# Two-layer sequence trunk with RWKV, HGRN and windowed attention streams

A Trainium2 kernel in Tile, and a series of changes to it. Each change is traced through the code, then its result is given.

For each of two layers the kernel normalises and projects 2304 tokens, runs three token mixers, and projects their gated outputs back with a residual. Large matmuls use hi/lo `F32R` splits accumulated in PSUM, and intermediate streams pass through DRAM scratch tiles. In `phase2` four generators (`rwkv`, `hgrn(0)`, `hgrn(1)`, `attn`) are interleaved at build time by a float clock: the one with the smallest `g[2]` has its clock raised by `g[1]` and emits code up to its next `yield`. `Hgrn` and `Attn` share the two PSUM slots of `wps`, while most other tiles have one or two slots per tag. Tile orders accesses through tracked dependencies, and the tiles of one tag get their slots in the order of the emitted code.

## The inputs

The reference program's inputs, by name, type and shape:

~~~text
x: float32 [1, 2048, 1024]
c: float32 [1, 1024]
ctx: float32 [1, 256, 1024]
c_ctx: float32 [1024]
mod_w: float32 [2, 1024, 3072]
mod_b: float32 [2, 3072]
norm_w: float32 [2, 1024]
w_in: float32 [2, 1024, 4096]
w_out: float32 [2, 1024, 1024]
rwkv_mu_prev: float32 [2, 1792]
rwkv_mu_next: float32 [2, 1792]
rwkv_w0: float32 [2, 2, 384]
rwkv_w2: float32 [2, 2, 64, 384]
rwkv_a0: float32 [2, 2, 384]
rwkv_a2: float32 [2, 2, 64, 384]
rwkv_k_k: float32 [2, 384]
rwkv_k_a: float32 [2, 384]
rwkv_r_k: float32 [2, 6, 64]
rwkv_gn_w: float32 [2, 384]
rwkv_gn_b: float32 [2, 384]
rwkv_vres_w1: float32 [1, 1024, 32]
rwkv_vres_w2: float32 [1, 32, 384]
rwkv_vres_b: float32 [1, 384]
hgrn_lb_logits: float32 [2, 2, 256]
hgrn_norm_w: float32 [2, 256]
attn_sink: float32 [2, 6]
final_norm_w: float32 [1024]
~~~

## The kernel

This version passes the check below. Parts that the changes do not touch are left out, as marked.

~~~python
from contextlib import ExitStack
import numpy as np
import concourse.bass as bass
import concourse.tile as tile
from concourse import mybir
from concourse._compat import with_exitstack
F32 = mybir.dt.float32
F32R = mybir.dt.float32r
BF16 = mybir.dt.bfloat16
I32 = mybir.dt.int32
AF = mybir.ActivationFunctionType
ALU = mybir.AluOpType
AX = mybir.AxisListType
PSUM = bass.MemoryType.PSUM
CFG = dict(lo=-300, xb=3, tm=4, pa=3, ch=1, pq=2, wps=2, ahead=100, he=90, ae=80, mo=1500, hd=1, wq=2, rb=3)
L = 2
D = 1024
KD = 8
TC = 256
TL = 2048
T = TC + TL
NT = T // 128
SWEEP = [[(256, 512), (768, 512), (0, 256)], [(1280, 512), (1792, 512)]]
BLK = 256
HALF_E = 0.6065306597126334
PCOL = {}
_n = 0
for _name, _w in [
    ("mup", 14), ("mun", 14), ("w0", 6), ("a0", 6), ("kk", 3), ("ka", 3), ("rk", 3),
    ("gnw", 3), ("gnb", 3), ("vb", 3), ("lb", 8), ("nw", 8), ("modb", 24), ("hnw", 2),
]:
    PCOL[_name] = (_n, _w)
    _n += _w
NPAR = _n
def W(ap, n):
    return ap[:, n:n + 1]
class Trunk:
    def __init__(self, ctx, tc, io, scr):
        self.ctx, self.tc, self.nc, self.io, self.scr = ctx, tc, tc.nc, io, scr
    def pool(self, ctx, name, bufs, side="left", psum=False):
        kw = {"space": PSUM} if psum else {}
        return ctx.enter_context(self.tc.tile_pool(name=name, bufs=bufs, side=side, reuse_waits="tile", **kw))
    def act(self, out, in_, func, bias=None, scale=None, accum=None):
        kw = {}
        if bias is not None:
            kw["bias"] = bias
        if scale is not None:
            kw["scale"] = scale
        if accum is not None:
            kw["accum_out"] = accum
        return self.nc.scalar.activation(out=out, in_=in_, func=func, **kw)
    def mm(self, out, lhsT, rhs, start=True, stop=True):
        return self.nc.tensor.matmul(out=out, lhsT=lhsT, rhs=rhs, start=start, stop=stop)
    def tr(self, out, in_):
        p = in_.shape[0]
        return self.nc.tensor.transpose(out, in_, self.ident[0:p, 0:p])
    def tt(self, out, a, b, op, eng=None):
        return (eng or self.nc.vector).tensor_tensor(out=out, in0=a, in1=b, op=op)
    def ts(self, out, a, s1, op0, s2=None, op1=None, eng=None):
        e = eng or self.nc.vector
        if op1 is None:
            return e.tensor_scalar(out=out, in0=a, scalar1=s1, scalar2=None, op0=op0)
        return e.tensor_scalar(out=out, in0=a, scalar1=s1, scalar2=s2, op0=op0, op1=op1)
    def stt(self, out, a, s, b, op0, op1, eng=None):
        return (eng or self.nc.vector).scalar_tensor_tensor(out=out, in0=a, scalar=s, in1=b, op0=op0, op1=op1)
    def setup(self):
        nc, io = self.nc, self.io
        cp = self.ctx.enter_context(self.tc.tile_pool(name="const", bufs=1))
        self.cp = cp
        self.ident = cp.tile([128, 128], F32, name="ident")
        nc.sync.dma_start(out=self.ident, in_=io["c_ident"])
        self.bones = cp.tile([128, 128], F32, name="bones")
        nc.sync.dma_start(out=self.bones, in_=io["c_bones"])
        self.par, self.der = [], []
        for l in range(L):
            p = cp.tile([128, NPAR], F32, name=f"par{l}")
            nc.sync.dma_start(out=p, in_=io["params"][l])
            self.par.append(p)
        cv = cp.tile([128, KD, 2], F32, name="cvec")
# ... lines 80 to 83 left out
        self.eps6 = cp.tile([128, 1], F32, name="eps6")
        nc.vector.memset(self.eps6, 1e-6)
        self.epsg = cp.tile([128, 1], F32, name="epsg")
        nc.vector.memset(self.epsg, 64e-5)
        self.mu0 = []
        for l in range(L):
            m = cp.tile([128, 14], F32, name=f"mu0_{l}")
# ... lines 91 to 94 left out
        mx = cp.tile([128, 4], F32, name="lbmx")
        self.tt(mx, lg[0], lg[1], ALU.max)
        e = cp.tile([128, 2, 4], F32, name="lbe")
# ... lines 98 to 100 left out
        sm = cp.tile([128, 4], F32, name="lbs")
# ... lines 102 to 106 left out
        for l in range(L):
            b = cp.tile([128, 4], F32, name=f"lb{l}")
# ... lines 109 to 113 left out
            c1 = cp.tile([128, 4], F32, name=f"lbc{l}")
            self.ts(c1, b, -1.0, ALU.mult, 1.0, ALU.add)
            c2 = cp.tile([128, 4], F32, name=f"lbn{l}")
# ... lines 117 to 121 left out
        for l in range(L):
            h = cp.tile([128, 18], F32, name=f"half{l}")
# ... lines 124 to 128 left out
    def P(self, l, name):
        o, w = PCOL[name]
        return self.par[l][:, o:o + w]
    def modulation(self, l, side="left"):
        nc, io = self.nc, self.io
        mc = self.cp.tile([128, KD, 2, 2], F32, name=f"modc{l}")
        self.modc[l] = mc
        with ExitStack() as ph:
            wp = self.pool(ph, f"mw{l}", 4, side)
            sp = self.pool(ph, f"ms{l}", 1, side)
            pp = self.pool(ph, f"mp{l}", 1, side, True)
            sil = sp.tile([128, KD, 32], F32, name="sil")
            nc.vector.memset(sil, 0.0)
            nc.vector.tensor_copy(sil[:, :, 0:2], self.sil)
            for g in range(2):
                nb = 4 - 2 * g
                ps = pp.tile([128, 512], F32, name="mps", tag=f"mps{g}")
                for kh in range(2):
                    ws = []
                    for b in range(nb):
                        w = wp.tile([128, 4, 512], F32, name="mw", tag="mw")
# ... lines 150 to 155 left out
                raw = sp.tile([128, 512], F32, name="raw", tag="raw")
                self.act(raw[0:n], ps[0:n], AF.Identity)
                if g == 0:
                    pt = pp.tile([128, 4, 128], F32, name="mpt", tag="mps1")
                    for m in range(4):
                        self.tr(pt[:, m], raw[:, 128 * m:128 * m + 128])
                    cols = sp.tile([128, 16, 2], F32, name="cols")
# ... lines 163 to 169 left out
                else:
                    mb = sp.tile([128, 1024], F32, name="mb")
                    nc.sync.dma_start(out=mb, in_=io["mod_b_gate"][l:l + 1, :].to_broadcast([128, 1024]))
                    for i in range(2):
                        for b in range(2):
                            pg = pp.tile([128, 512], F32, name="mpg", tag="mpg")
                            r = 32 * b + i
                            self.mm(pg, self.ident[0:64, r:r + 1].to_broadcast([64, 128]), raw[0:64])
                            gt = sp.tile([128, 512], F32, name="gt", tag="gt", bufs=2)
                            self.tt(gt, pg, mb[:, 512 * b:512 * b + 512], ALU.add)
                            nc.sync.dma_start(out=self.scr["gate"][l, i, :, 512 * b:512 * b + 512], in_=gt)
    def norm_block(self, l, src, t0, n):
        nc = self.nc
        hi = self.hp.tile([128, KD, n], F32R, name="hhi", tag="hhi")
        lo = self.hp.tile([128, KD, n], F32R, name="hlo", tag="hlo")
# ... lines 185 to 187 left out
        for i in range(n // 128):
            x = self.np.tile([128, D], F32, name="x", tag="x", bufs=CFG["xb"])
            nc.sync.dma_start(out=x, in_=src(t0 // 128 + i))
            st = self.np.tile([128, 2], F32, name="st", tag="st", bufs=4)
            sq = self.np.tile([128, D], BF16, name="sq", tag="hf", bufs=2)
# ... lines 193 to 197 left out
        for k in range(0, KD, 2):
            ps = self.pax.tile([128, 2, n], F32, name="pa", tag="pa")
            hf = self.np.tile([128, 2, n], F32, name="hf", tag="hf", bufs=2)
# ... lines 201 to 205 left out
            self.act(hi[:, k:k + 2], hf, AF.Identity)
            self.tt(lo[:, k:k + 2], hf, hi[:, k:k + 2].bitcast(F32), ALU.subtract, nc.gpsimd if k % 4 else None)
        return hi, lo
    def inproj_phase(self, l, src, prep, start=None):
        nc, io, S = self.nc, self.io, self.scr
# ... lines 211 to 216 left out
        with ExitStack() as ph:
# ... lines 218 to 220 left out
            self.pbp, sbp, kp = pool("pb", 1), pool("sb", 2), pool("keep", 1)
            self.tmp = pool("tm", CFG["tm"])
            self.pax = pool("pa", 2, psum=True)
            self.pin = pool("pi", 3, psum=True)
            keep = kp.tile([128, 14, 2], F32, name="keep")
            raw, spl = {}, {}
            seq = [(sw, j) for sw in range(2) for j in order]
            def load(n):
                if n < len(seq):
                    w = wrp.tile([128, KD, 128], F32, name="wraw", tag="wraw")
                    j = seq[n][1]
                    (nc.sync, nc.scalar, nc.gpsimd)[CFG["wq"]].dma_start(out=w, in_=io["vw1"][l - 1] if j == 32 else io["w_in"][l, j])
                    raw[n] = w
            def split(n):
                if n < len(seq):
                    w = raw.pop(n)
                    hi = wsp.tile([128, KD, 128], F32R, name="whi", tag="whi")
                    lo = wsp.tile([128, KD, 128], F32R, name="wlo", tag="wlo")
                    nc.gpsimd.tensor_copy(hi, w)
                    self.tt(lo, w, hi.bitcast(F32), ALU.subtract, nc.gpsimd)
                    spl[n] = (hi, lo)
            load(0)
            split(0)
# ... lines 244 to 246 left out
            for sw in range(2):
# ... lines 248 to 250 left out
                for pos, j in enumerate(order):
                    split(n + 1)
                    load(n + 2)
                    hi, lo = spl.pop(n)
                    n += 1
                    skip = last and j in free
                    shifted = j < 14
                    if shifted:
                        pb = self.pbp.tile([128, 1282], F32, name="pb", tag="pb")
# ... lines 260 to 265 left out
                    s = sbp.tile([128, 1280], F32, name="s", tag="s")
                    base = 0 if sw == 0 else (1279 if shifted else 1280)
                    for t0, bn in SWEEP[sw]:
                        if skip and t0 == 0:
                            continue
                        ps = self.pin.tile([128, 512], F32, name="ps", tag="ps")
                        for a in range(0, bn, BLK):
                            i = 0
                            hh, hl = h[t0 + a]
                            for k in range(KD):
                                for wt, ht in ((hi, hh), (lo, hh), (hi, hl)):
                                    self.mm(ps[:, a:a + BLK], wt[:, k, :], ht[:, k, :], i == 0, i == 23)
                                    i += 1
# ... lines 279 to 303 left out
                    if pos == 7:
                        prep.add((range(4), range(8, 3, -1))[sw])
                    for _ in range(CFG["pa"]):
                        with self.tc.high_priority(offset=CFG["lo"]):
                            prep.advance()
    def evac(self, l, j, o, p, off, n):
        if j in (16, 17, 18, 19):
            self.act(o, p, AF.Sigmoid)
            if l == 0:
                if off == 256 or off == 0 and not self.fopen:
                    self.fraw = self.pbp.tile([128, 1282], F32, name="pb", tag="pb")
                    self.fopen = True
                self.nc.vector.tensor_copy(self.fraw[:, off:off + n], p)
        elif j in (22, 23, 29, 30, 31):
            self.act(o, p, AF.Identity, scale=0.5)
        else:
            self.act(o, p, AF.Identity)
    fopen = False
    def silu_half(self, s2):
        for a in range(0, s2.shape[1], 512):
            v = s2[:, a:min(a + 512, s2.shape[1])]
            g = self.tmp.tile([128, 512], F32, name="t", tag="t")[:, 0:v.shape[1]]
            self.act(g, v, AF.Tanh)
            self.stt(v, g, 1.0, v, ALU.add, ALU.mult)
    def post(self, l, j, s, base, blks):
# ... lines 329 to 332 left out
        tmp = lambda n: self.tmp.tile([128, 512], F32, name="t", tag="t")[:, 0:n]
        pax = lambda n: self.pax.tile([128, 512], F32, name="pa", tag="pa")[:, 0:n]
# ... lines 335 to 425 left out
    def tokmajor(self, s, base, blks, name, i):
        nc = self.nc
        for t0, n in blks:
            ps = self.pax.tile([128, 512], F32, name="pa", tag="pa")
            o = self.tmp.tile([128, 512], F32, name="t", tag="t")
# ... lines 431 to 442 left out
class RwkvPrep:
    def __init__(self, t, l, ph):
# ... lines 445 to 447 left out
        self.p1 = t.pool(ph, f"ap1{l}", 1, "right")
        self.pp = t.pool(ph, f"aps{l}", 2, "right", True)
        self.pm = t.pool(ph, f"apm{l}", 1, "right", True)
        self.todo, self.done, self.cur = [], set(), None
        self.mask = st.tile([128, 2, 64], F32, name="amask")
        nc.sync.dma_start(out=self.mask, in_=io["c_amask"])
        self.scanm = st.tile([128, 768], F32, name="scanm")
        nc.sync.dma_start(out=self.scanm, in_=io["c_scan"])
        self.w2 = st.tile([128, 384], F32, name="w2")
        nc.sync.dma_start(out=self.w2, in_=io["w2"][l])
        self.a2 = st.tile([128, 384], F32, name="a2")
        nc.sync.dma_start(out=self.a2, in_=io["a2"][l])
        self.Pt = [st.tile([128, 12, 65], F32, name=f"P{z}") for z in range(2)]
        nc.vector.memset(self.Pt[0][:, :, 0:1], 1.0)
        nc.vector.memset(self.Pt[1][:, :, 64:65], 1.0)
        self.can = st.tile([128, 1024], F32, name="can")
        self.inv = st.tile([128, 1024], F32, name="inv")
        nc.gpsimd.memset(self.inv, 0.0)
        nc.gpsimd.memset(self.can, 0.0)
        self.XT = st.tile([128, 6, 4, 64], F32, name="XT")
        nc.gpsimd.memset(self.XT, 0.0)
    def ps(self, shape):
        return self.pp.tile(shape, F32, name="aps", tag="aps")
    def add(self, windows):
        self.todo += windows
    def advance(self):
        while True:
            if self.cur is None:
                if not self.todo:
                    return False
                self.w = self.todo.pop(0)
                self.cur = self.window(self.w)
            if next(self.cur, 1) != 1:
                return True
            self.done.add(self.w)
            self.cur = None
    def need(self, w):
        while w not in self.done:
            self.advance()
    def window(self, w):
# ... lines 488 to 491 left out
        T_ = lambda shape, n, bufs=1: self.p1.tile(shape, F32, name=n, tag=n, bufs=bufs)
# ... lines 493 to 496 left out
        def load():
            for n in ("r", "k", "kk"):
                if n == "r" and lowr:
                    continue
                d[n] = T_([128, 3, 256], "l" + n)
                nc.sync.dma_start(out=d[n], in_=S[n][:, :, t0:t0 + 256].rearrange("i p t -> p i t"))
        M = T_([128, 6, 4, 64], "M", 2)
        XT = self.XT
        v3 = lambda a: a.rearrange("p i (c s) -> p (i c) s", s=64)
        f3 = lambda a: a.rearrange("p (c s) -> p c s", s=64)
        for z in range(2):
            load()
            yield
            th, ta, kd = T_([128, 768], "th"), T_([128, 768], "ta"), T_([128, 768], "kd")
            P = self.Pt[z]
            rows = slice(64 * z, 64 * z + 64)
# ... lines 513 to 523 left out
            for p in range(3):
                t.act(kd[:, p * 256:(p + 1) * 256], ta[:, p * 256:(p + 1) * 256], AF.Identity, scale=W(half, 12 + p), bias=W(half, 15 + p))
            o = 1 - z
            t.act(P[:, :, o:o + 64], f3(th), AF.Exp)
            t.act(th, th, AF.Exp, scale=-1.0)
            yield
            t.stt(f3(ta), f3(ta), 1.0, v3(d["kk"]), ALU.add, ALU.mult)
            t.tt(f3(kd), f3(kd), v3(d["k"]), ALU.mult)
            kp = v3(d["kk"])
            t.tt(kp, kp, P[:, :, z:z + 64], ALU.mult)
            t.tt(ta, ta, th, ALU.mult)
            t.tt(kd, kd, th, ALU.mult)
            if lowr:
                rt = T_([128, 12, 64], "lr")
# ... lines 538 to 544 left out
            yield
            for f, src in enumerate((rt, kp) + ((f3(ta), f3(kd)) if z == 0 else (f3(kd), f3(ta)))):
                v = src.rearrange("p (i c) s -> p i c s", c=4)
                nc.sync.dma_start(out=S["KB"][z, 4 * w:4 * w + 4, :, :, 64 * f:64 * f + 64].rearrange("c p i s -> p i c s"), in_=v)
# ... lines 549 to 559 left out
            for g, b in enumerate((0, 1) if z == 0 else (1, 0)):
                q = 2 * z + g
                for hp in range(2):
                    rb = slice(64 * hp + 32 * b, 64 * hp + 32 * b + 32)
                    nc.sync.dma_start(out=Lx[q, 12 * hp:12 * hp + 12].rearrange("u s t -> s u t"),
                                      in_=M[rb, 3 * z:3 * z + 3, :, 32 * b:32 * b + 32].rearrange("s p c t -> s (p c) t"))
                dst = self.inv if z == 0 else self.can
                nc.sync.dma_start(out=dst[32 * q:32 * q + 24, :], in_=Lx[q].rearrange("u s t -> u (s t)"))
# ... lines 568 to 586 left out
        for q in range(4):
# ... lines 588 to 592 left out
            for hp in range(2):
                rb = slice(64 * hp + 32 * b, 64 * hp + 32 * b + 32)
                nc.sync.dma_start(out=XT[rb, 3 * z:3 * z + 3, :, 32 * b:32 * b + 32].rearrange("s p c t -> s (p c) t"),
                                  in_=Dx[q, 12 * hp:12 * hp + 12].rearrange("u r c -> r u c"))
                if g == 0:
                    nc.sync.dma_start(out=daT[rb], in_=Dx[4 + z, 12 * hp:12 * hp + 12].rearrange("u r c -> r u c"))
        yield
        G = self.pm.tile([128, 12, 32], F32, name="apm", tag="apm")
# ... lines 601 to 610 left out
        O = self.pm.tile([128, 12, 32], F32, name="apm", tag="apm")
# ... lines 612 to 624 left out
class RwkvSeq:
    def __init__(self, t, l, ph, prepd):
# ... lines 627 to 629 left out
        self.p2 = t.pool(ph, f"rp2{l}", 2)
        self.pp = t.pool(ph, f"rps{l}", CFG["ch"], psum=True)
        self.pq = t.pool(ph, f"rpq{l}", CFG["pq"], psum=True)
        self.mask = st.tile([128, 3, 64], F32, name="rmask")
        nc.sync.dma_start(out=self.mask, in_=io["c_rmask"])
        self.KZ = [st.tile([128, 2, 3, 2, 128], F32, name=f"KZ{i}") for i in range(2)]
# ... lines 636 to 639 left out
        self.ld, self.pr = {}, {}
        self.ahead = CFG["ahead"]
    def T_(self, shape, n, bufs=2):
        return self.p2.tile(shape, F32, name=n, tag=n, bufs=bufs)
    def chunk(self, z, s):
        return s if z == 0 else (3 - s if s < 4 else 39 - s)
    def load(self, s):
        if s >= 36:
            return
        nc, S = self.nc, self.t.scr
        KZ = self.KZ[s % 2]
        BK = self.T_([128, 2, 3, 128], "BKs")
        XT, UV = self.T_([128, 2, 3, 64], "XTs"), self.T_([128, 2, 3, 128], "UVs")
        for z in range(2):
            c = self.chunk(z, s)
            self.prepd.need(c // 4)
            nc.sync.dma_start(out=BK[:, z], in_=S["KB"][z, c, :, :, 128:256])
            for hp in range(2):
                r = slice(64 * hp, 64 * hp + 64)
                nc.sync.dma_start(out=KZ[r, z, :, hp], in_=S["KB"][z, c, r, :, 0:128])
            nc.sync.dma_start(out=XT[:, z], in_=S["XD"][z, c])
            nc.sync.dma_start(out=UV[64 * (1 - z):64 * (1 - z) + 64, z], in_=S["vtok"][64 * c:64 * c + 64, :].rearrange("t (p c) -> t p c", c=128))
        self.ld[s] = (BK, KZ, XT, UV)
    def prep(self, s):
# ... lines 664 to 666 left out
        BK, KZ, XT, UV = self.ld[s]
        W_ = lambda shape: self.pq.tile(shape, F32, name="pq", tag="pq")
        AM, LK = self.T_([128, 2, 3, 2, 64], "AM"), self.T_([128, 3, 2, 64], "LK", 1)
# ... lines 670 to 698 left out
    def step(self, s):
        t, nc, l = self.t, self.nc, self.l
        BK, KZ, XT, UV = self.ld.pop(s)
        AM, bkt, lk = self.pr.pop(s)
        S0 = self.S0
        hi = lambda: t.tc.high_priority(offset=self.ahead)
        half = (slice(0, 64), slice(64, 128))
        units = [(z, p, hp, half[hp]) for z in range(2) for p in range(3) for hp in range(2)]
        B_ = lambda n: self.pp.tile([128, 2, 3, 64], F32, name=n, tag="R")
        with hi():
            R = B_("R")
# ... lines 710 to 714 left out
        with hi():
            U = B_("U")
# ... lines 717 to 721 left out
        yield
        with hi():
            Sn = B_("Sn")
            for z, p, hp, r in units:
# ... lines 726 to 731 left out
        if s >= 4 or l < L - 1:
            ys = self.T_([128, 2, 3, 64], "ys", 1)
            Y = self.pq.tile([128, 2, 3, 64], F32, name="pq", tag="pq")
            for z, p, hp, r in units:
                t.mm(Y[r, z, p], S0[r, z, p], KZ[r, z, p, hp, 0:64], True, False)
                t.mm(Y[r, z, p], UV[:, z, p, r], AM[:, z, p, hp], False, True)
            t.act(ys, Y, AF.Identity)
            for z in range(2):
                c = self.chunk(z, s)
                nc.sync.dma_start(out=t.scr["yr"][z, c], in_=ys[:, z])
        yield
class Hgrn:
    def __init__(self, t, l, ph):
        self.t, self.l, self.nc = t, l, t.nc
        tc, nc, io = t.tc, t.nc, t.io
        st = t.pool(ph, f"hst{l}", 1)
        self.p = t.pool(ph, f"hp2{l}", 2)
        self.scanm = st.tile([128, 512], F32, name="hscan")
        nc.sync.dma_start(out=self.scanm, in_=io["c_scan2"])
        self.lm = st.tile([128, 2, 7, 32], I32, name="lm")
        nc.sync.dma_start(out=self.lm, in_=io["c_lmask"].bitcast(I32))
        zero = lambda shape, n: (lambda a: (nc.gpsimd.memset(a, 0.0), a)[1])(st.tile(shape, F32, name=n))
        self.att = [zero([128, 8, 128], f"hatt{z}") for z in range(2)]
        self.qz = [zero([128, 4, 2, 128], f"hqz{z}") for z in range(2)]
        self.Qz = [[zero([128, 4, 2, 64], f"hQz{z}{j}") for j in range(2)] for z in range(2)]
        self.S = [self.p.tile([128, 3, 2, 64], F32, name=f"hS{z}", tag=f"hS{z}") for z in range(2)]
        for a in self.S:
            nc.vector.memset(a[:, 2], 0.0)
        self.nQ = [0, 0]
    def window(self, z, s):
        t, nc, l, S = self.t, self.nc, self.l, self.t.scr
        w = s if z == 0 or s == 0 else 9 - s
        t0 = 256 * w
        outp = w > 0 or l < L - 1
        T_ = lambda shape, n, bufs=1: self.p.tile(shape, F32, name=n, tag=n, bufs=bufs)
        P_ = lambda shape: t.wps.tile(shape, F32, name="wps", tag="wps")
        half = (slice(0, 64), slice(64, 128))
        cm = lambda a: a.rearrange("i p t -> p i t")
        k, g, b = T_([128, 2, 256], f"hk{z}", CFG["hd"]), T_([128, 2, 256], f"hg{z}", CFG["hd"]), T_([128, 2, 256], f"hb{z}")
        nc.sync.dma_start(out=k, in_=cm(S["hk"][z, :, :, t0:t0 + 256]))
        nc.sync.dma_start(out=g, in_=cm(S["hg"][z, :, :, t0:t0 + 256]))
        vt = T_([128, 2, 256], f"hvt{z}")
        nc.sync.dma_start(out=vt, in_=S["itok"][t0:t0 + 256, 0:256].rearrange("(c p) v -> p c v", p=128))
        qz = self.qz[z]
        if outp:
            for hp in range(2):
                for i in range(2):
                    nc.sync.dma_start(out=qz[half[hp], 2 * i:2 * i + 2, hp], in_=S["hq"][i, half[hp], t0:t0 + 256].rearrange("p (c t) -> p c t", t=128))
        yield
        fl = lambda a: a.rearrange("p i t -> p (i t)")
        u4 = lambda a: a.rearrange("p i (c s) -> p (i c) s", s=128)
        if z == 0:
            nc.vector.tensor_tensor_scan(out=fl(b), data0=self.scanm, data1=fl(g), initial=0.0, op0=ALU.mult, op1=ALU.add)
        else:
            nc.vector.tensor_tensor_scan(out=fl(b)[:, ::-1], data0=self.scanm, data1=fl(g)[:, ::-1], initial=0.0, op0=ALU.mult, op1=ALU.add)
        last = 127 if z == 0 else 0
        bl = u4(b)[:, :, last:last + 1]
        kd = T_([128, 2, 256], f"hkd{z}")
        t.tt(u4(kd), bl.to_broadcast([128, 4, 128]), u4(b), ALU.subtract, nc.gpsimd)
        t.act(kd, kd, AF.Exp)
        t.tt(kd, kd, k, ALU.mult)
        dec = T_([128, 4, 1], "hdec", 2)
        t.act(dec, bl, AF.Exp)
        yield
        ps = P_([128, 4, 128])
        for u in range(4):
            t.tr(ps[:, u], u4(kd)[:, u])
        kt = T_([128, 4, 128], "hkt")
        t.act(kt, ps, AF.Identity)
        ps = P_([128, 4, 64])
        for i in range(2):
            for c in range(2):
                for hp in range(2):
                    t.mm(ps[half[hp], 2 * i + c], kt[:, 2 * i + c, half[hp]], vt[:, c, 128 * i + 64 * hp:128 * i + 64 * hp + 64])
        kv = T_([128, 4, 64], "hkv")
        t.act(kv, ps, AF.Identity)
        prev = self.S[z]
        st = self.S[z] = self.p.tile([128, 3, 2, 64], F32, name=f"hS{z}", tag=f"hS{z}")
        nc.gpsimd.tensor_copy(st[:, 0], prev[:, 2])
        for n in range(2):
            c = n if z == 0 else 1 - n
            for i in range(2):
                t.stt(st[:, n + 1, i], st[:, n, i], dec[:, 2 * i + c], kv[:, 2 * i + c], ALU.mult, ALU.add)
        yield
        if not outp:
            return
# ... lines 818 to 823 left out
        sec = 1 - z
        def products(lhs, rhs, lv, out):
            ps = P_([128, 4, 2, 32])
            for u in range(4):
                for e in range(2):
                    t.mm(ps[half[e], u], lhs[:, u, half[e]], rhs(u, e))
            for e in range(2):
                o = out(half[e], slice(64 * e, 64 * e + 64))
                m, d = self.lm[half[e], z:z + 1, lv].to_broadcast([64, 8, 32]), ps[half[e]].rearrange("p u x t -> p (u x) t")
                if len(o.shape) == 4:
                    m, d = (a.rearrange("p u (m h) -> p u m h", h=o.shape[3]) for a in (m, d))
                nc.vector.copy_predicated(o, m, d)
        two = lambda a: a.rearrange("p u (m x) -> p u m x", x=2)
        qx = lambda x: (lambda u, e: two(qz[:, u, :, 64 * e:64 * e + 64])[:, :, :, x])
        ax = lambda x: (lambda r, c: two(att[r, :, c])[:, :, :, x])
        products(u4(k), qx(z), 6, ax(z))
        f = T_([128, 2, 256], f"hE{z}", 2)
        t.act(two(f)[:, :, :, z], two(g)[:, :, :, sec], AF.Exp)
        t.tt(two(f)[:, :, :, z], two(f)[:, :, :, z], two(k)[:, :, :, z], ALU.mult)
        nc.gpsimd.tensor_copy(two(f)[:, :, :, sec], two(k)[:, :, :, sec])
        products(u4(f), qx(sec), 5, ax(sec))
        yield
        for lv, h in enumerate((64, 32, 16, 8, 4, 2)):
            E, Qz = T_([128, 2, 256], f"hE{z}", 2), self.Qz[z][self.nQ[z] % 2]
            self.nQ[z] += 1
            bx, ex, kx = (a.rearrange("p i (m x h) -> p (i m) x h", x=2, h=h) for a in (b, E, k))
            nm = 512 // (2 * h)
            ref = bx[:, :, z, (h - 1 if z == 0 else 0):(h if z == 0 else 1)].to_broadcast([128, nm, h])
            t.tt(ex[:, :, z], ref, bx[:, :, z], ALU.subtract, nc.gpsimd)
            t.tt(ex[:, :, sec], bx[:, :, sec], ref, ALU.subtract, nc.gpsimd)
            t.act(E, E, AF.Exp)
            t.tt(ex[:, :, z], ex[:, :, z], kx[:, :, z], ALU.mult)
            qh = lambda a: a.rearrange("p u (m x h) -> p u m x h", x=2, h=h)[:, :, :, sec]
            for hp in range(2):
                r = half[hp]
                t.tt(Qz[r, :, hp].rearrange("p u (m h) -> p u m h", h=h), qh(u4(E)[r]), qh(qz[r, :, hp]), ALU.mult)
            if h == 64:
                ps = P_([128, 2, 2, 64])
                for u in range(4):
                    t.mm(ps[half[u % 2], u // 2], u4(E)[:, u, half[z]], Qz[:, u])
                for x in range(2):
                    t.act(att[half[z], :, half[sec]].rearrange("p (i c x) t -> p c i x t", i=2, c=2)[:, x], ps[half[x]], AF.Identity)
            else:
                products(u4(E), lambda u, e: Qz[:, u, :, 32 * e:32 * e + 32], lv - 1, lambda r, c: qh(att[r, :, c]))
            yield
        Y = P_([128, 4, 128])
        for i in range(2):
            for c in range(2):
                u = 2 * i + c
                for hp in range(2):
                    r = half[hp]
                    t.mm(Y[r, u], st[r, c if z == 0 else 1 - c, i], u4(qb)[r, u], True, False)
                    t.mm(Y[r, u], vt[:, c, 128 * i + 64 * hp:128 * i + 64 * hp + 64], att[:, 2 * u + hp], False, True)
        ys = qb
        t.act(u4(ys), Y, AF.Identity)
        nc.sync.dma_start(out=S["yh"][z, w], in_=ys)
        yield
class Attn:
    def __init__(self, t, l, ph):
        self.t, self.l, self.nc = t, l, t.nc
        tc, nc, io, S = t.tc, t.nc, t.io, t.scr
        st = t.pool(ph, f"cst{l}", 1, "right")
        self.pp = t.pool(ph, f"cps{l}", 1, "right", True)
        self.p = t.pool(ph, f"cp2{l}", 2, "right")
        self.khi = st.tile([128, 2, T], F32R, name="khi")
        self.klo = st.tile([128, 2, T], F32R, name="klo")
        self.mk = st.tile([128, 3, 128], BF16, name="band")
        mf = self.p.tile([128, 3, 128], F32, name="bandf", bufs=1)
# ... lines 892 to 894 left out
        self.V = st.tile([128, NT, 128], F32, name="aV")
        nc.sync.dma_start(out=self.V, in_=S["itok"][:, 256:384].rearrange("(n p) v -> p n v", p=128))
        self.sink = st.tile([128, 6], F32, name="sink")
        nc.sync.dma_start(out=self.sink, in_=io["sink"][l:l + 1, :].to_broadcast([128, 6]))
        self.nsink = st.tile([128, 6], F32, name="nsink")
        t.ts(self.nsink, self.sink, -1.0, ALU.mult)
        self.ones = st.tile([128, 64], F32, name="ones64")
        nc.vector.memset(self.ones, 1.0)
        self.st = {}
    def T_(self, shape, nm, dt=F32, bufs=None):
        return self.p.tile(shape, dt, name=nm, tag=nm, bufs=bufs)
    def keyblock(self):
        nc, t = self.nc, self.t
        a = 256 * self.nk
        self.nk += 1
        c = slice(a, a + 256)
        k = self.p.tile([128, 2, 256], F32, name="kraw", tag="kraw")
        for hp in range(2):
            nc.sync.dma_start(out=k[64 * hp:64 * hp + 64], in_=t.scr["ak"][:, c].rearrange("(g p) t -> p g t", g=2))
        nc.gpsimd.tensor_copy(self.khi[:, :, c], k)
        t.tt(self.klo[:, :, c], k, self.khi[:, :, c].bitcast(F32), ALU.subtract, nc.gpsimd)
    def keys(self, n):
        return [0, 1] + ([m for m in (n - 1, n, n + 1) if 2 <= m < NT] if n >= 2 else [])
    def load(self, n):
        nc, S, t = self.nc, self.t.scr, self.t
        c = slice(128 * n, 128 * n + 128)
        q = self.T_([128, 6, 128], "aq", bufs=1)
        for hp in range(2):
            nc.sync.dma_start(out=q[64 * hp:64 * hp + 64], in_=S["aq"][:, :, c].rearrange("i (x p) t -> p (i x) t", x=2))
        qs = self.T_([128, 6, 128], "aqs", F32R)
        nc.gpsimd.tensor_copy(qs, q)
        t.tt(qs[64:128], q[64:128], qs[64:128].bitcast(F32), ALU.subtract, nc.gpsimd)
        sg = self.T_([128, 3, 128], "asg", bufs=3)
        nc.sync.dma_start(out=sg, in_=S["sga"][:, :, c].rearrange("i p t -> p i t"))
        self.st[n] = dict(qs=qs, sg=sg, nmx=self.T_([128, 6], "nmx"), sums=self.T_([128, 6, 2], "sums"))
    def scores(self, n, i):
        t, nc = self.t, self.nc
# ... lines 932 to 935 left out
        c = self.pp.tile([128, 2, 256], F32, name="sc", tag="sc")
        s = self.pp.tile([128, 2, 512], F32, name="sl", tag="sl") if nl else None
        for x in range(2):
            h = 2 * i + x
            g = h // 3
            t.mm(c[:, x], qs[:, h], self.khi[:, g, 0:256], True, False)
            t.mm(c[:, x], qs[:, h], self.klo[:, g, 0:256], False, True)
            if nl:
                a, e = 128 * loc[0], 128 * loc[-1] + 128
                o = s[:, x, 0:e - a]
                t.mm(o, qs[:, h], self.khi[:, g, a:e], True, False)
                ends = [(j, m - n) for j, m in enumerate(loc) if m != n]
                t.mm(o, qs[:, h], self.klo[:, g, a:e], False, False)
# ... lines 949 to 965 left out
    def apply(self, n, i, pr):
        t, nc = self.t, self.nc
        P_ = lambda shape: t.wps.tile(shape, F32, name="wps", tag="wps")
# ... lines 969 to 988 left out
        O = P_([128, 128])
# ... lines 990 to 995 left out
    def final(self, n):
# ... lines 997 to 1006 left out
        Rb = t.wps.tile([128, 3, 128], F32, name="wps", tag="wps")
# ... lines 1008 to 1013 left out
    def stream(self, blocks):
        units = [(n, i) for n in blocks for i in range(3)]
        prob = {}
        for u in range(len(units) + 1):
            if u < len(units):
                n, i = units[u]
                if i == 0:
                    while self.nk < 9 and 2 * self.nk <= n + 3:
                        self.keyblock()
                    if u == 0:
                        self.load(n)
                    if u + 3 < len(units):
                        self.load(units[u + 3][0])
                self.scores(n, i)
                prob[u] = self.st[n]["pr"]
                yield
            if u > 0:
                n, i = units[u - 1]
                yield from self.apply(n, i, prob.pop(u - 1))
                if i == 2:
                    yield from self.final(n)
def phase2(t, l, prep, pctx):
    nc = t.nc
    with ExitStack() as ph:
        t.wps = t.pool(ph, f"wps{l}", CFG["wps"], psum=True)
        rw, hg = RwkvSeq(t, l, ph, prep), Hgrn(t, l, ph)
        def hgrn(z):
            for s in range(9):
                yield from hg.window(z, s)
        def rwkv():
            for s in range(36):
                a, b = rw.step(s), rw.prep(s + 1)
                for g in (a, b, b, a, b, b, a, b, b, a):
                    next(g, None)
                    yield
                rw.load(s + 2)
        def attn():
            while prep.advance():
                yield
            pctx.close()
            with ExitStack() as ac:
                at = Attn(t, l, ac)
                yield from at.stream(list(range(0 if l == 0 else 2, NT)))
        left = 17 * len(prep.todo) + 8
        streams = [[rwkv(), 36 * 10, 0.0, 1.0], [hgrn(0), 9 * 10, 0.0, CFG["he"] / 100], [hgrn(1), 9 * 10, 0.01, CFG["he"] / 100],
                   [attn(), left + 48 * 6, 0.0, CFG["ae"] / 100]]
        for s in range(2):
            rw.load(s)
        for _ in rw.prep(0):
            pass
        live = [[a, (e - b) / n, b] for a, n, b, e in streams]
        while live:
            g = min(live, key=lambda v: v[2])
            g[2] += g[1]
            if next(g[0], 1) == 1:
                live.remove(g)
class Readout:
    def __init__(self, t, l, ph):
        self.t, self.l, self.nc = t, l, t.nc
        nc, io = t.nc, t.io
        self.p = t.pool(ph, f"op{l}", 1, "right")
        ow = t.pool(ph, f"ow{l}", 1, "right")
        st = t.pool(ph, f"ost{l}", 1, "right")
        self.po = t.pool(ph, f"opo{l}", 3, "right", True)
        self.pa = t.pool(ph, f"opa{l}", 2, "right", True)
        self.whi = st.tile([128, KD, D], F32R, name="wohi")
        self.wlo = st.tile([128, KD, D], F32R, name="wolo")
        for k in range(KD):
            w = ow.tile([128, D], F32, name="wo", tag="wo")
# ... lines 1083 to 1085 left out
        self.cen = st.tile([128, 128], F32, name="cen")
        t.stt(self.cen, t.bones, -1.0 / 64, t.ident, ALU.mult, ALU.add)
        self.gate = None
        if l == L - 1:
            self.fnw = ow.tile([128, D], F32, name="fnw", tag="wo")
            nc.sync.dma_start(out=self.fnw, in_=io["fnw"].to_broadcast([128, D]))
    def T_(self, shape, n, bufs=1, dt=F32):
        return self.p.tile(shape, dt, name=n, tag=n, bufs=bufs)
    def outputs(self, w):
        t, nc, l, S = self.t, self.nc, self.l, self.t.scr
        tk = slice(256 * w, 256 * w + 256)
        P_ = lambda: self.pa.tile([128, 2, 256], F32, name="ops", tag="ops")
        def load(src, n, shape, bufs=1):
            a = self.T_(shape, n, bufs)
            nc.sync.dma_start(out=a, in_=src)
            return a
# ... lines 1102 to 1106 left out
        Y, SQ = self.T_([128, 5, 256], "oY"), self.T_([128, 5, 256], "oSQ")
        hi, lo = self.T_([128, KD, 256], "ohi", 2, F32R), self.T_([128, KD, 256], "olo", 2, F32R)
        t.tt(y0, y0, y1, ALU.add, nc.gpsimd)
        t.tt(Y[:, 3:5], h0, h1, ALU.add, nc.gpsimd)
# ... lines 1111 to 1141 left out
        for a, b, y in ((5, 8, yav), (0, 5, nt(Y))):
            t.act(nt(hi[:, a:b]), y, AF.Identity)
            t.tt(nt(lo[:, a:b]), y, nt(hi[:, a:b]).bitcast(F32), ALU.subtract, nc.gpsimd)
        return hi, lo
    def project(self, w, hi, lo, src, dst):
        t, nc, l = self.t, self.nc, self.l
# ... lines 1148 to 1153 left out
        for m in range(2):
# ... lines 1155 to 1157 left out
            for e in range(2):
                d = slice(512 * e, 512 * e + 512)
                ps = self.po.tile([128, 512], F32, name="opo", tag="opo")
                a = 0
                for k in range(KD):
                    for yt, wt in ((hi, self.whi), (lo, self.whi), (hi, self.wlo)):
                        t.mm(ps, yt[:, k, c], wt[:, k, d], a == 0, a == 23)
                        a += 1
# ... lines 1166 to 1176 left out
def readout(t, l, src, dst):
    with ExitStack() as ph:
        o = Readout(t, l, ph)
        order = ([0] if l < L - 1 else []) + [4, 5, 3, 6, 2, 7, 1, 8]
        y = o.outputs(order[0])
        for n, w in enumerate(order):
            nxt = o.outputs(order[n + 1]) if n + 1 < len(order) else None
            o.project(w, *y, src, dst)
            y = nxt
SCRATCH = dict(
# ... lines 1187 to 1191 left out
def trunk_kernel(tc, io, out):
    nc = tc.nc
    with ExitStack() as ctx:
        dp = ctx.enter_context(tc.tile_pool(name="scratch", bufs=1, space=bass.MemoryType.DRAM))
        scr = {n: dp.tile(list(s), F32, name="scr_" + n) for n, s in SCRATCH.items()}
        t = Trunk(ctx, tc, io, scr)
        t.setup()
        t.vw2 = t.cp.tile([32, 384], F32, name="vw2")
        nc.sync.dma_start(out=t.vw2, in_=io["vw2"])
        t.vbh = t.cp.tile([128, 3], F32, name="vbh")
        t.ts(t.vbh, t.P(1, "vb"), 0.5, ALU.mult)
        t.pc = t.cp.tile([128, 2, 3, 36], F32, name="pc")
        xs = lambda i: scr["xs"][128 * i:128 * i + 128]
        x0 = lambda i: io["ctx"][128 * i:128 * i + 128] if i < 2 else io["x"][128 * i - TC:128 * i - TC + 128]
        res = lambda i: out[128 * i - TC:128 * i - TC + 128]
        for l in range(L):
            src, dst = (x0, xs) if l == 0 else (xs, res)
            if l == 0:
                t.modulation(0)
                with tc.high_priority(offset=-CFG["mo"]):
                    t.modulation(1, "right")
            pctx = ctx.enter_context(ExitStack())
            prep = RwkvPrep(t, l, pctx)
            t.inproj_phase(l, src, prep)
            phase2(t, l, prep, pctx)
            readout(t, l, src, dst)
# ... lines 1218 to 1258 left out
def layout(x, c, ctx, c_ctx, mod_w, mod_b, norm_w, w_in, w_out,
           rwkv_mu_prev, rwkv_mu_next, rwkv_w0, rwkv_w2, rwkv_a0, rwkv_a2,
           rwkv_k_k, rwkv_k_a, rwkv_r_k, rwkv_gn_w, rwkv_gn_b,
           rwkv_vres_w1, rwkv_vres_w2, rwkv_vres_b,
           hgrn_lb_logits, hgrn_norm_w, attn_sink, final_norm_w):
    o = {"x": x[0], "ctx": ctx[0]}
    o["cvec"] = np.stack([np.asarray(c)[0].reshape(8, 128), np.asarray(c_ctx).reshape(8, 128)], -1).transpose(1, 0, 2)
    o["mod_w"] = np.asarray(mod_w).reshape(2, 8, 128, 6, 512).transpose(0, 3, 2, 1, 4)
    o["mod_b_gate"] = mod_b[:, 2048:]
    o["w_in"] = np.asarray(w_in).reshape(2, 8, 128, 32, 128).transpose(0, 3, 2, 1, 4)
    o["w_out"] = np.asarray(w_out).reshape(2, 8, 128, 1024).transpose(0, 2, 1, 3)
    v = np.zeros((1, 1024, 128), np.float32)
    v[:, :, :32] = rwkv_vres_w1
    o["vw1"] = v.reshape(1, 8, 128, 128).transpose(0, 2, 1, 3)
    o["vw2"] = rwkv_vres_w2[0]
    o["w2"], o["a2"] = np.asarray(rwkv_w2).reshape(2, 128, 384), np.asarray(rwkv_a2).reshape(2, 128, 384)
    lb = np.asarray(hgrn_lb_logits).reshape(2, 2, 2, 128).transpose(1, 0, 2, 3).reshape(1, 8, 128)
    lb = np.broadcast_to(lb, (2, 8, 128))
    vb = np.concatenate([np.zeros((1, 384), np.float32), np.asarray(rwkv_vres_b)], 0)
    cols = [np.asarray(a).reshape(2, -1, 128) for a in (
        rwkv_mu_prev, rwkv_mu_next, rwkv_w0, rwkv_a0, rwkv_k_k, rwkv_k_a, rwkv_r_k, rwkv_gn_w, rwkv_gn_b, vb, lb,
        norm_w, mod_b, hgrn_norm_w)]
    o["params"] = np.concatenate(cols, 1).transpose(0, 2, 1)
    o["sink"] = attn_sink
    o["fnw"] = np.asarray(final_norm_w).reshape(1, 1024)
    o.update(constants())
    return {k: np.ascontiguousarray(a, np.float32) for k, a in o.items()}
def kernel(**inputs):
    import concourse.bacc as bacc
    from concourse.bass_utils import run_bass_kernel_spmd
    nc = bacc.Bacc("TRN2", target_bir_lowering=False, num_devices=1)
    arrays = {f"in_{k}_dram": a for k, a in layout(**inputs).items()}
    io = {k[3:-5]: nc.dram_tensor(k, a.shape, F32, kind="ExternalInput").ap() for k, a in arrays.items()}
    out = nc.dram_tensor("out_0_dram", (TL, D), F32, kind="ExternalOutput").ap()
    with tile.TileContext(nc) as tc:
        trunk_kernel(tc, io, out)
    r = run_bass_kernel_spmd(nc, [arrays], core_ids=[0])
    return np.asarray(r.results[0]["out_0_dram"]).reshape(1, TL, D)
~~~

## The check

Each version is built for the chip and then run in the instruction-level simulator with its race detector on. The run must end, and the outputs must be finite and agree with the reference within bounds. A version can fail by a data race (a PSUM bank conflict among them), a semaphore race, a deadlock, NaN or inf, wrong values, a read of memory that it has not written, or a refusal by the build. The simulator fills memory that was never written with NaN and refuses most reads of bytes that still belong to an earlier tile. Tile gives a tile its slot at its first write; tiles of one tag take their slots in the order in which the code first writes them, while other ready work may be reordered; a deadlock over slots is found when the kernel is built.

## Change 1, to the kernel above

~~~diff
--- before.py
+++ after.py
@@ -753,11 +753,11 @@
         zero = lambda shape, n: (lambda a: (nc.gpsimd.memset(a, 0.0), a)[1])(st.tile(shape, F32, name=n))
         self.att = [zero([128, 8, 128], f"hatt{z}") for z in range(2)]
         self.qz = [zero([128, 4, 2, 128], f"hqz{z}") for z in range(2)]
-        self.Qz = [[zero([128, 4, 2, 64], f"hQz{z}{j}") for j in range(2)] for z in range(2)]
+        self.Qz = [zero([128, 4, 2, 64], f"hQz{j}") for j in range(2)]
         self.S = [self.p.tile([128, 3, 2, 64], F32, name=f"hS{z}", tag=f"hS{z}") for z in range(2)]
         for a in self.S:
             nc.vector.memset(a[:, 2], 0.0)
-        self.nQ = [0, 0]
+        self.nQ = 0
     def window(self, z, s):
         t, nc, l, S = self.t, self.nc, self.l, self.t.scr
         w = s if z == 0 or s == 0 else 9 - s
@@ -786,7 +786,7 @@
             nc.vector.tensor_tensor_scan(out=fl(b)[:, ::-1], data0=self.scanm, data1=fl(g)[:, ::-1], initial=0.0, op0=ALU.mult, op1=ALU.add)
         last = 127 if z == 0 else 0
         bl = u4(b)[:, :, last:last + 1]
-        kd = T_([128, 2, 256], f"hkd{z}")
+        kd = T_([128, 2, 256], "hkd")
         t.tt(u4(kd), bl.to_broadcast([128, 4, 128]), u4(b), ALU.subtract, nc.gpsimd)
         t.act(kd, kd, AF.Exp)
         t.tt(kd, kd, k, ALU.mult)
@@ -844,8 +844,8 @@
         products(u4(f), qx(sec), 5, ax(sec))
         yield
         for lv, h in enumerate((64, 32, 16, 8, 4, 2)):
-            E, Qz = T_([128, 2, 256], f"hE{z}", 2), self.Qz[z][self.nQ[z] % 2]
-            self.nQ[z] += 1
+            E, Qz = T_([128, 2, 256], "hE", 2), self.Qz[self.nQ % 2]
+            self.nQ += 1
             bx, ex, kx = (a.rearrange("p i (m x h) -> p (i m) x h", x=2, h=h) for a in (b, E, k))
             nm = 512 // (2 * h)
             ref = bx[:, :, z, (h - 1 if z == 0 else 0):(h if z == 0 else 1)].to_broadcast([128, nm, h])
~~~

The change makes both directions of `Hgrn` share one pair of zeroed `Qz` buffers under a single counter, one `hkd` tag, and one two-slot `hE` tag for the level loop. Two things are to be checked: whether a `kd` held across a `yield` can always free its only slot for the other direction, and whether each level's matmuls read their own direction's `Qz`, with zeros in the unwritten halves.

`kd` is written in a window's second call and read by `t.tr(ps[:, u], u4(kd)[:, u])` in its third. The window's printed lines yield eleven times, six of them in the level loop, and layer 0 outputs every window, so window 8 writes `kd` in call 89 and transposes in call 90, counting from 0. The clocks at call 89 are 0.89 and 0.89011: direction 0 takes the only `hkd` slot and direction 1 waits. At call 90 both clocks should read 0.9. Above 0.5, each float addition rounds 0.9/90 up by 5 and 0.89/90 down by 31 units of 2**-59. The sums are 0.9000000000000006 and 0.8999999999999979, so `min` runs direction 1 first.

Its `ps` thus precedes direction 0's in `wps`. It needs direction 1's `kd`, which waits for direction 0's `kd`. That is freed only by direction 0's transposes, whose `ps` must come later. The circle is closed.

`Qz` is harmless. Both directions write only the blocks `Qz[r, :, hp]`, so the zeros survive, and each level's matmuls are in the call that writes it.

Verdict: it deadlocks.

Result: the version deadlocked.

~~~text
DeadlockException: Deadlock detected!
Tile wo_24697 (needed by I-24698, InstDMACopy from kernel.py::1083) is waiting for a slot of tag 'wo' (without tag= or offset=, a tile's tag is its name) of pool 'ow0' (bufs=1); all of that tag's slots are held by wo_24693.
Tile or_24803 (needed by I-24804, InstDMACopy from kernel.py::1100) is waiting for a slot of tag 'or' (without tag= or offset=, a tile's tag is its name) of pool 'op0' (bufs=1); all of that tag's slots are held by or_24731.
Tile ok_24805 (needed by I-24806, InstDMACopy from kernel.py::1100) is waiting for a slot of tag 'ok' (without tag= or offset=, a tile's tag is its name) of pool 'op0' (bufs=1); all of that tag's slots are held by ok_24774.
[cut]
~~~

## Change 2, to the kernel above

~~~diff
--- before.py
+++ after.py
@@ -12,7 +12,7 @@
 ALU = mybir.AluOpType
 AX = mybir.AxisListType
 PSUM = bass.MemoryType.PSUM
-CFG = dict(lo=-300, xb=3, tm=4, pa=3, ch=1, pq=2, wps=2, ahead=100, he=90, ae=80, mo=1500, hd=1, wq=2, rb=3)
+CFG = dict(lo=-300, xb=3, tm=4, pa=3, ch=1, pq=2, wps=2, ahead=100, he=92, ae=94, mo=1500, hd=1, wq=2, rb=3)
 L = 2
 D = 1024
 KD = 8
@@ -786,7 +786,7 @@
             nc.vector.tensor_tensor_scan(out=fl(b)[:, ::-1], data0=self.scanm, data1=fl(g)[:, ::-1], initial=0.0, op0=ALU.mult, op1=ALU.add)
         last = 127 if z == 0 else 0
         bl = u4(b)[:, :, last:last + 1]
-        kd = T_([128, 2, 256], f"hkd{z}")
+        kd = T_([128, 2, 256], "hkd")
         t.tt(u4(kd), bl.to_broadcast([128, 4, 128]), u4(b), ALU.subtract, nc.gpsimd)
         t.act(kd, kd, AF.Exp)
         t.tt(kd, kd, k, ALU.mult)
@@ -1290,7 +1290,7 @@
     arrays = {f"in_{k}_dram": a for k, a in layout(**inputs).items()}
     io = {k[3:-5]: nc.dram_tensor(k, a.shape, F32, kind="ExternalInput").ap() for k, a in arrays.items()}
     out = nc.dram_tensor("out_0_dram", (TL, D), F32, kind="ExternalOutput").ap()
-    with tile.TileContext(nc) as tc:
+    with tile.TileContext(nc, schedule_with_timeline_sim=True) as tc:
         trunk_kernel(tc, io, out)
     r = run_bass_kernel_spmd(nc, [arrays], core_ids=[0])
     return np.asarray(r.results[0]["out_0_dram"]).reshape(1, TL, D)
~~~

The change gives both `Hgrn` directions one `hkd` tag, raises `he` and `ae`, and builds the kernel with `schedule_with_timeline_sim=True`. Two things are to be checked: whether the transposes that release one direction's `kd` can always be placed without waiting on the other direction's `kd`, and whether the `wps` tiles of `Hgrn` and `Attn` always obtain slots in the new interleaving and schedule.

`kd` is first written in call 11s+1 of a direction and read by the transposes in call 11s+2, since the window yields eleven times and layer 0 outputs all windows. For window 8 these are calls 89 and 90. With `he=92` the clocks at call 89 are 0.90978 and 0.90989, so direction 0's `kd` holds the one `hkd` slot and direction 1's waits. Call 90 should be a tie at 0.92. Above 0.5 each addition rounds direction 0's step up by 12 units of 2**-59 and direction 1's down by 23. The sums are 0.9200000000000013 and 0.9199999999999986, so direction 1's transposes are emitted first.

`wps` has two slots, handed out in code order, so direction 0's `ps` comes after direction 1's. Direction 1's transposes need its `kd`; that needs the slot of direction 0's `kd`; that is freed by direction 0's transposes; those need the later `ps`. Only ready work can be reordered, and nothing in this circle is ready.

Verdict: it deadlocks.

Result: the version deadlocked.

~~~text
DeadlockException: Deadlock detected!
Tile hkd_23862 (needed by I-23863, InstTensorTensor from kernel.py::58) is waiting for a slot of tag 'hkd' (without tag= or offset=, a tile's tag is its name) of pool 'hp20' (bufs=1); all of that tag's slots are held by hkd_23855.
Tile hE0_24303 (needed by I-24304, InstTensorTensor from kernel.py::58) is waiting for a slot of tag 'hE0' (without tag= or offset=, a tile's tag is its name) of pool 'hp20' (bufs=2); all of that tag's slots are held by hE0_24123, hE0_24197.
Tile hE1_24285 (needed by I-24286, InstTensorTensor from kernel.py::58) is waiting for a slot of tag 'hE1' (without tag= or offset=, a tile's tag is its name) of pool 'hp20' (bufs=2); all of that tag's slots are held by hE1_24093, hE1_24183.
[cut]
~~~

## Change 3, to the kernel above

~~~diff
--- before.py
+++ after.py
@@ -12,7 +12,7 @@
 ALU = mybir.AluOpType
 AX = mybir.AxisListType
 PSUM = bass.MemoryType.PSUM
-CFG = dict(lo=-300, xb=3, tm=4, pa=3, ch=1, pq=2, wps=2, ahead=100, he=90, ae=80, mo=1500, hd=1, wq=2, rb=3)
+CFG = dict(lo=-300, xb=3, tm=4, pa=3, ch=1, pq=2, wps=2, ahead=100, he=82, ae=86, mo=1500, hd=2, wq=2, rb=3)
 L = 2
 D = 1024
 KD = 8
@@ -753,11 +753,11 @@
         zero = lambda shape, n: (lambda a: (nc.gpsimd.memset(a, 0.0), a)[1])(st.tile(shape, F32, name=n))
         self.att = [zero([128, 8, 128], f"hatt{z}") for z in range(2)]
         self.qz = [zero([128, 4, 2, 128], f"hqz{z}") for z in range(2)]
-        self.Qz = [[zero([128, 4, 2, 64], f"hQz{z}{j}") for j in range(2)] for z in range(2)]
+        self.Qz = [zero([128, 4, 2, 64], f"hQz{j}") for j in range(2)]
         self.S = [self.p.tile([128, 3, 2, 64], F32, name=f"hS{z}", tag=f"hS{z}") for z in range(2)]
         for a in self.S:
             nc.vector.memset(a[:, 2], 0.0)
-        self.nQ = [0, 0]
+        self.nQ = 0
     def window(self, z, s):
         t, nc, l, S = self.t, self.nc, self.l, self.t.scr
         w = s if z == 0 or s == 0 else 9 - s
@@ -786,7 +786,7 @@
             nc.vector.tensor_tensor_scan(out=fl(b)[:, ::-1], data0=self.scanm, data1=fl(g)[:, ::-1], initial=0.0, op0=ALU.mult, op1=ALU.add)
         last = 127 if z == 0 else 0
         bl = u4(b)[:, :, last:last + 1]
-        kd = T_([128, 2, 256], f"hkd{z}")
+        kd = T_([128, 2, 256], "hkd")
         t.tt(u4(kd), bl.to_broadcast([128, 4, 128]), u4(b), ALU.subtract, nc.gpsimd)
         t.act(kd, kd, AF.Exp)
         t.tt(kd, kd, k, ALU.mult)
@@ -798,6 +798,7 @@
             t.tr(ps[:, u], u4(kd)[:, u])
         kt = T_([128, 4, 128], "hkt")
         t.act(kt, ps, AF.Identity)
+        yield
         ps = P_([128, 4, 64])
         for i in range(2):
             for c in range(2):
@@ -837,15 +838,15 @@
         qx = lambda x: (lambda u, e: two(qz[:, u, :, 64 * e:64 * e + 64])[:, :, :, x])
         ax = lambda x: (lambda r, c: two(att[r, :, c])[:, :, :, x])
         products(u4(k), qx(z), 6, ax(z))
-        f = T_([128, 2, 256], f"hE{z}", 2)
+        f = T_([128, 2, 256], "hE", 2)
         t.act(two(f)[:, :, :, z], two(g)[:, :, :, sec], AF.Exp)
         t.tt(two(f)[:, :, :, z], two(f)[:, :, :, z], two(k)[:, :, :, z], ALU.mult)
         nc.gpsimd.tensor_copy(two(f)[:, :, :, sec], two(k)[:, :, :, sec])
         products(u4(f), qx(sec), 5, ax(sec))
         yield
         for lv, h in enumerate((64, 32, 16, 8, 4, 2)):
-            E, Qz = T_([128, 2, 256], f"hE{z}", 2), self.Qz[z][self.nQ[z] % 2]
-            self.nQ[z] += 1
+            E, Qz = T_([128, 2, 256], "hE", 2), self.Qz[self.nQ % 2]
+            self.nQ += 1
             bx, ex, kx = (a.rearrange("p i (m x h) -> p (i m) x h", x=2, h=h) for a in (b, E, k))
             nm = 512 // (2 * h)
             ref = bx[:, :, z, (h - 1 if z == 0 else 0):(h if z == 0 else 1)].to_broadcast([128, nm, h])
@@ -1055,7 +1056,7 @@
                 at = Attn(t, l, ac)
                 yield from at.stream(list(range(0 if l == 0 else 2, NT)))
         left = 17 * len(prep.todo) + 8
-        streams = [[rwkv(), 36 * 10, 0.0, 1.0], [hgrn(0), 9 * 10, 0.0, CFG["he"] / 100], [hgrn(1), 9 * 10, 0.01, CFG["he"] / 100],
+        streams = [[rwkv(), 36 * 10, 0.0, 1.0], [hgrn(0), 9 * 11, 0.0, CFG["he"] / 100], [hgrn(1), 9 * 11, 0.01, CFG["he"] / 100],
                    [attn(), left + 48 * 6, 0.0, CFG["ae"] / 100]]
         for s in range(2):
             rw.load(s)
~~~

The change shares `Qz`, `hkd` and `hE` between the `Hgrn` directions, doubles the `hk` and `hg` buffers, adds a `yield` after `kt` is written, and adjusts stream pacing. Two things are to be checked: whether a `kd` held across its `yield` can free the one `hkd` slot, and whether `kt`, in its one `hkt` slot across the new `yield`, can be released given the two `wps` slots.

With the added `yield` a window yields twelve times, so in layer 0 window 8 writes `kd` in call 97, transposes into `kt` in call 98 and reads `kt` in call 99. The clock of `hgrn(1)` trails by 0.01·(1 − k/99), so up to call 98 direction 0 comes first. Direction 0's transposes therefore precede direction 1's in `wps`, and the `hkd` slot is freed.

`hkt` has one slot. In call 98 direction 0's `kt` takes it, and direction 1's `t.act(kt, ps, AF.Identity)` waits with its `ps` holding one `wps` slot. At call 99 both clocks should reach 0.82. Above 0.5 each addition rounds direction 0's step up by 31 units of 2**-59 and direction 1's down by 1. The sums are 0.820000000000002 and 0.8199999999999997, so direction 1's `ps = P_([128, 4, 64])` is ordered first.

Its matmuls read direction 1's `kt`, which waits for direction 0's `kt`. That is freed by direction 0's matmuls, whose `ps` must come after direction 1's. Nothing in the circle can move.

Verdict: it deadlocks.

Result: the version deadlocked.

~~~text
DeadlockException: Deadlock detected!
Tile hE_23653 (needed by I-23654, InstTensorTensor from kernel.py::58) is waiting for a slot of tag 'hE' (without tag= or offset=, a tile's tag is its name) of pool 'hp20' (bufs=2); all of that tag's slots are held by hE_23523, hE_23553.
Tile hkt_23334 (needed by I-23335, InstActivation from kernel.py::51) is waiting for a slot of tag 'hkt' (without tag= or offset=, a tile's tag is its name) of pool 'hp20' (bufs=1); all of that tag's slots are held by hkt_23327.
Tile wraw_26986 (needed by I-26987, InstDMACopy from kernel.py::232) is waiting for a slot of tag 'wraw' (without tag= or offset=, a tile's tag is its name) of pool 'wr1' (bufs=1); all of that tag's slots are held by wraw_26809.
[cut]
~~~

## Change 4, to the kernel above

~~~diff
--- before.py
+++ after.py
@@ -12,7 +12,7 @@
 ALU = mybir.AluOpType
 AX = mybir.AxisListType
 PSUM = bass.MemoryType.PSUM
-CFG = dict(lo=-300, xb=3, tm=4, pa=3, ch=1, pq=2, wps=2, ahead=100, he=90, ae=80, mo=1500, hd=1, wq=2, rb=3)
+CFG = dict(lo=-300, xb=3, tm=4, pa=3, ch=1, pq=2, wps=2, ahead=100, he=92, ae=94, mo=1500, hd=1, wq=2, rb=3)
 L = 2
 D = 1024
 KD = 8
@@ -1290,7 +1290,7 @@
     arrays = {f"in_{k}_dram": a for k, a in layout(**inputs).items()}
     io = {k[3:-5]: nc.dram_tensor(k, a.shape, F32, kind="ExternalInput").ap() for k, a in arrays.items()}
     out = nc.dram_tensor("out_0_dram", (TL, D), F32, kind="ExternalOutput").ap()
-    with tile.TileContext(nc) as tc:
+    with tile.TileContext(nc, schedule_with_timeline_sim=True) as tc:
         trunk_kernel(tc, io, out)
     r = run_bass_kernel_spmd(nc, [arrays], core_ids=[0])
     return np.asarray(r.results[0]["out_0_dram"]).reshape(1, TL, D)
~~~

The change raises `he` and `ae`, which set the pacing of the `Hgrn` and attention streams, and builds the kernel with `schedule_with_timeline_sim=True`. Two things are to be checked: whether the two `wps` slots shared by `Hgrn` and `Attn` can always be released in the new order, and whether `Attn` tiles placed after `pctx.close()` wait for every access to the `RwkvPrep` tiles whose memory they reuse.

Every `wps` tile of `Hgrn` is filled and emptied within one call: by `t.act(kt, ps, AF.Identity)`, by the `kv` copy, by `copy_predicated`, or by the copies into `att` and `ys`. `Hgrn` thus never holds one slot across a `yield`. Apart from `wps`, `Attn` works from its own pools and scratch, and its printed lines read nothing that `Hgrn` computes.

In layer 0 `hgrn(1)` overtakes `hgrn(0)` in the last window. The shared one-slot tags `hkt` and `hkv` are written and last read in one call, so either order suits them. `kd` and `dec` cross a `yield`, but `hkd0` and `hkd1` are separate tags and `hdec` has two slots, enough for one live tile per direction. A waiting first write always has the readers it waits for earlier in the code, whatever ready work the scheduler picks.

`pctx.close()` runs after `prep.advance()` returns False, when the 4 + 5 windows added are done. Later `need` calls emit nothing. A tile's release depends on all its accessors, so the new schedule cannot put `Attn` tiles ahead of them.

Verdict: it passes the check.

Result: the version passed the check.

## Change 5, to the kernel above

~~~diff
--- before.py
+++ after.py
@@ -12,7 +12,7 @@
 ALU = mybir.AluOpType
 AX = mybir.AxisListType
 PSUM = bass.MemoryType.PSUM
-CFG = dict(lo=-300, xb=3, tm=4, pa=3, ch=1, pq=2, wps=2, ahead=100, he=90, ae=80, mo=1500, hd=1, wq=2, rb=3)
+CFG = dict(lo=-300, xb=3, tm=4, pa=3, ch=1, pq=2, wps=2, ahead=100, he=82, ae=86, mo=1500, hd=2, wq=2, rb=3)
 L = 2
 D = 1024
 KD = 8
@@ -753,11 +753,11 @@
         zero = lambda shape, n: (lambda a: (nc.gpsimd.memset(a, 0.0), a)[1])(st.tile(shape, F32, name=n))
         self.att = [zero([128, 8, 128], f"hatt{z}") for z in range(2)]
         self.qz = [zero([128, 4, 2, 128], f"hqz{z}") for z in range(2)]
-        self.Qz = [[zero([128, 4, 2, 64], f"hQz{z}{j}") for j in range(2)] for z in range(2)]
+        self.Qz = [zero([128, 4, 2, 64], f"hQz{j}") for j in range(2)]
         self.S = [self.p.tile([128, 3, 2, 64], F32, name=f"hS{z}", tag=f"hS{z}") for z in range(2)]
         for a in self.S:
             nc.vector.memset(a[:, 2], 0.0)
-        self.nQ = [0, 0]
+        self.nQ = 0
     def window(self, z, s):
         t, nc, l, S = self.t, self.nc, self.l, self.t.scr
         w = s if z == 0 or s == 0 else 9 - s
@@ -786,7 +786,7 @@
             nc.vector.tensor_tensor_scan(out=fl(b)[:, ::-1], data0=self.scanm, data1=fl(g)[:, ::-1], initial=0.0, op0=ALU.mult, op1=ALU.add)
         last = 127 if z == 0 else 0
         bl = u4(b)[:, :, last:last + 1]
-        kd = T_([128, 2, 256], f"hkd{z}")
+        kd = T_([128, 2, 256], "hkd")
         t.tt(u4(kd), bl.to_broadcast([128, 4, 128]), u4(b), ALU.subtract, nc.gpsimd)
         t.act(kd, kd, AF.Exp)
         t.tt(kd, kd, k, ALU.mult)
@@ -837,15 +837,15 @@
         qx = lambda x: (lambda u, e: two(qz[:, u, :, 64 * e:64 * e + 64])[:, :, :, x])
         ax = lambda x: (lambda r, c: two(att[r, :, c])[:, :, :, x])
         products(u4(k), qx(z), 6, ax(z))
-        f = T_([128, 2, 256], f"hE{z}", 2)
+        f = T_([128, 2, 256], "hE", 2)
         t.act(two(f)[:, :, :, z], two(g)[:, :, :, sec], AF.Exp)
         t.tt(two(f)[:, :, :, z], two(f)[:, :, :, z], two(k)[:, :, :, z], ALU.mult)
         nc.gpsimd.tensor_copy(two(f)[:, :, :, sec], two(k)[:, :, :, sec])
         products(u4(f), qx(sec), 5, ax(sec))
         yield
         for lv, h in enumerate((64, 32, 16, 8, 4, 2)):
-            E, Qz = T_([128, 2, 256], f"hE{z}", 2), self.Qz[z][self.nQ[z] % 2]
-            self.nQ[z] += 1
+            E, Qz = T_([128, 2, 256], "hE", 2), self.Qz[self.nQ % 2]
+            self.nQ += 1
             bx, ex, kx = (a.rearrange("p i (m x h) -> p (i m) x h", x=2, h=h) for a in (b, E, k))
             nm = 512 // (2 * h)
             ref = bx[:, :, z, (h - 1 if z == 0 else 0):(h if z == 0 else 1)].to_broadcast([128, nm, h])
@@ -1055,7 +1055,7 @@
                 at = Attn(t, l, ac)
                 yield from at.stream(list(range(0 if l == 0 else 2, NT)))
         left = 17 * len(prep.todo) + 8
-        streams = [[rwkv(), 36 * 10, 0.0, 1.0], [hgrn(0), 9 * 10, 0.0, CFG["he"] / 100], [hgrn(1), 9 * 10, 0.01, CFG["he"] / 100],
+        streams = [[rwkv(), 36 * 10, 0.0, 1.0], [hgrn(0), 9 * 11, 0.0, CFG["he"] / 100], [hgrn(1), 9 * 11, 0.01, CFG["he"] / 100],
                    [attn(), left + 48 * 6, 0.0, CFG["ae"] / 100]]
         for s in range(2):
             rw.load(s)
~~~

The change shares `Qz`, `hkd` and `hE` between the `Hgrn` directions, doubles the `hk` and `hg` buffers, and adjusts the pacing of the `Hgrn` and attention streams. Two things are to be checked: whether a `kd` held across a `yield` can always free the only `hkd` slot for the other direction, and whether each `products` call reads its own direction's data from the shared `Qz` and `hE` buffers.

In layer 0 `kd` is written in call 11s+1 and transposed in call 11s+2, as the window yields eleven times. The clocks now use `9 * 11` calls, so `hgrn(1)` trails by 0.01·(1 − k/99). At the last call of layer 0 that emits code, k = 98, that is still 0.0001, far above float error; layer 1 makes 91 calls. Direction 0's transposes therefore always precede direction 1's in `wps`. When direction 1's `kd` waits, no `wps` tile ahead of the freeing transposes needs it. The next `kd` of direction 0 comes ten calls after its own transposes (two after the first window of layer 1), behind direction 1's.

`f` and `E` are written and last read within one call, so the two `hE` slots turn over in code order. Each level writes both `ex[:, :, z]` and `ex[:, :, sec]`, leaving no element from the other direction. `Qz` is bound once per level and its matmuls are in that call; the next writer of that buffer waits for them. Both directions write only `Qz[r, :, hp]`, so the zeroed blocks survive.

Space also fits: sharing frees 10 KiB per partition and `hd=2` adds 8 KiB.

Verdict: it passes the check.

Result: the version passed the check.
